# A change to a kernel

A Trainium2 kernel in raw Bass. Each change is traced through the code before it is run; then its result is given, and at the end why.

## The inputs

From the reference program:

~~~python
D_MODEL = 1024
BATCH = 1
SEQ = 512
DEPTH = 1
CHUNK = 64
Q_BLOCK = 128
PLE_DIM = 256
D_MIX = D_MODEL
D_ATTN = D_MIX // 2
D_CONV = D_MIX - D_ATTN
N_HEADS_A = 4
HEAD_DIM_V = D_ATTN // N_HEADS_A
HEAD_DIM_QK = HEAD_DIM_V // 2
CONV_WIDTH = 3
N_IN_PARTS = 8
D_IN = 4 * D_ATTN + 4 * D_CONV
EPS = 1e-6
SUBLN_EPS = 1e-5
N_META = 16
MLA_HEADS = 8
MLA_Q_RANK = 384
MLA_KV_RANK = 256
MLA_NOPE = 128
MLA_ROPE = 64
MLA_V = 128
ROPE_HALF = MLA_ROPE // 2
ROPE_THETA = 10000.0
GLA_HEADS = 4
GLA_DK = D_MODEL // 2
GLA_DV = D_MODEL
GLA_HK = GLA_DK // GLA_HEADS
GLA_HV = GLA_DV // GLA_HEADS
GLA_GATE_RANK = 16
GLA_TAU = 16.0
GLA_CHUNK = 16
PEER_HEADS = 8
PEER_NKEYS = 128
PEER_EXPERTS = PEER_NKEYS * PEER_NKEYS
PEER_QDIM = 256
PEER_HALF = PEER_QDIM // 2
PEER_TOPK = 16
PEER_BLOCK = 16
SPLITS = (MLA_Q_RANK, MLA_KV_RANK, MLA_ROPE, GLA_DK, GLA_DK, GLA_DV, GLA_GATE_RANK, GLA_DV, D_MODEL, D_MODEL)
_drawn_inputs = setup_inputs
def setup_inputs(seed=0):
    out = dict(first_inputs(seed))
    for name, value in second_inputs(seed + 1).items():
        if name != "x":
            out[name + "_2"] = value
    return out
def setup_inputs(seed=0):
    import zlib
    import numpy as np
    out = dict(_drawn_inputs(seed))
    spreads = {}
    factors = {'lambda_k1': 2.709,
     'lambda_q2': 2.903,
     'subln_gain': 3.712,
     'post_norm_gain': 2.822,
     'ple_norm_gain': 4.058,
     'norm_mix_2': 3.971,
     'mla_q_norm_2': 8.0,
     'mla_kv_norm_2': 8.0,
     'qn_nope_2': 8.0,
     'qn_pe_2': 8.0,
     'kn_nope_2': 8.0,
     'kn_pe_2': 8.0,
     'gla_b_a_2': 3.8,
     'gla_norm_2': 22.13,
     'norm_ffn_2': 25.768}
    for name, (base, spread) in spreads.items():
        noise = np.random.default_rng([zlib.crc32(name.encode()), seed]).standard_normal(out[name].shape)
        drawn = base * np.exp(spread * noise) if base else spread * noise
        out[name] = __import__('jax').numpy.asarray(drawn.astype(out[name].dtype))
    for name, factor in factors.items():
        out[name] = (out[name] * factor).astype(out[name].dtype)
    return out
~~~

## The kernel

This version passes the check below. Parts that the changes do not touch are left out, as marked.

~~~python
from contextlib import ExitStack
import numpy as np
import concourse.bass as bass
from concourse import mybir
F32 = mybir.dt.float32
BF16 = mybir.dt.bfloat16
F32R = mybir.dt.float32r
U32 = mybir.dt.uint32
ALU = mybir.AluOpType
ACT = mybir.ActivationFunctionType
AX_X = mybir.AxisListType.X
P = 128
D = 1024
KD = D // P
T = 512
TT = T // P
META = 16
TM = T + META
# ... lines 19 to 22 left out
SCALE_A = DQK ** -0.5
SLOPES = [2.0 ** (-8.0 * (h + 1) / HA) for h in range(HA)]
LAMBDA_INIT = 0.8 - 0.6
HM = 8
ROPE = 64
SCALE_M = (128 + ROPE) ** -0.5
# ... lines 29 to 31 left out
TAU = 16.0
# ... lines 33 to 38 left out
HALF = 64
# ... lines 40 to 56 left out
for _name, _n in (("ident", P), ("ones", P), ("heads64", P), ("rot", P), ("iota", P), ("dist", T),
                  ("levels", 8 * P), ("reset", TM), ("cos", TM), ("sin", TM)):
# ... lines 59 to 61 left out
VEC = {}
_at = 0
for _name, _n in (("pre", 8), ("mix", 8), ("subln", 1), ("conv", 12), ("post", 8), ("ple", 8), ("qnorm", 3),
                  ("kvnorm", 2), ("qn", 1), ("kn", 1), ("qp", 1), ("kp", 1), ("ba", 4), ("gnorm", 2),
                  ("ffn", 8), ("lam", 4), ("eps", 1), ("subeps", 1)):
# ... lines 67 to 70 left out
WEIGHTS = ([(name, 8, 256, True) for name in FRONT]
           + [(f"wo{m}", 8, 256, True) for m in range(4)] + [("ple", 2, 1024, False)]
           + [(f"pg{m}", 8, 256, True) for m in range(4)]
           + [("cq0", 8, 256, True), ("cq1", 8, 128, True), ("ckv0", 8, 128, True), ("ckv1", 8, 128, True),
              ("kpe0", 8, 128, True), ("uqn0", 3, 512, False), ("uqn1", 3, 512, False), ("uqp", 3, 512, False),
              ("ukv0", 2, 1024, False), ("ukv1", 2, 1024, False), ("gq0", 8, 256, True), ("gq1", 8, 256, True)]
# ... lines 77 to 82 left out
WSLOT = 2048
PIECE = 512
NW = 4
NU = 2
WN = {w[0]: n for n, w in enumerate(WEIGHTS)}
WAT = {}
_at = 0
for _name, _k, _n, _ in WEIGHTS:
    WAT[_name] = _at
    _at += _k * _n
SPLIT = [w[0] for w in WEIGHTS if w[3]]
UNITS_A = [(h, i) for h in range(HA) for i in range(TT)]
UNITS_M = [(h, i) for h in range(HM) for i in range(TT)]
SIDE_A = {u: (name[:-1], int(name[-1]))
# ... lines 97 to 103 stand in the diff
assert len(SIDE_M) == len(SIDES)
HALF_M = TM // 2
MF = slice(T - HALF_M, T + HALF_M)
EARLY, LATE = slice(0, ROPE), slice(P - ROPE, P)
def psum_jobs():
    jobs = [("lam",), ("ss", "n1")]
    jobs += [("q", 0), ("k", 0), ("turn",), ("v", 0)]
    jobs += [("S", 0), ("S", 1)]
    for u, (h, i) in enumerate(UNITS_A):
        if h and i == 0:
            jobs.append(("O", h - 1))
        if u in AHEAD_A:
            jobs.append(SIDE_A[u])
        jobs.append(("T", u))
        if u + 2 < len(UNITS_A):
            jobs.append(("S", u + 2))
        if u == 10:
            jobs.append(("ss", "sl0"))
        if u in SIDE_A and u not in AHEAD_A:
            jobs.append(SIDE_A[u])
    jobs.append(("O", HA - 1))
    jobs += [("wo", 0), ("ss", "sl1")]
    jobs += [("wo", m) for m in (1, 2, 3)] + [("ple", 0), ("ss", "post")] + [("ple", m) for m in (1, 2, 3)]
    jobs.append(("ss", "ple"))
# ... lines 128 to 146 stand in the diff
            jobs.append(("MO", h - 1))
        jobs.append(("MT", u))
        if u + 2 < len(UNITS_M):
            jobs.append(("MS", u + 2))
        if u in SIDE_M:
            jobs.append(SIDE_M[u])
    jobs.append(("MO", HM - 1))
    jobs.append(("z", 0))
    jobs += [("gv", 3, t) for t in range(1, TT + 1)]
    for h in range(HG):
        jobs += [("lev", h, 0), ("ta", h)] + [("lev", h, n) for n in (1, 2, 3)]
        if h + 1 < HG:
            jobs.append(("z", h + 1))
        jobs += [("lev", h, 4), ("lev", h, 5), ("oa", h), ("lev", h, 6), ("lev", h, 7), ("kd", h), ("st", h), ("go", h)]
    jobs.append(("gg", 0))
    jobs += [("ss", f"g{h}") for h in range(HG)]
# ... lines 163 to 166 left out
    jobs.append(("ss", "ffn"))
    jobs += [("pq", 0)]
    for h in range(HP):
        if h + 1 < HP:
            jobs.append(("pq", h + 1))
        jobs.append(("ps", h))
    return {key: n for n, key in enumerate(jobs)}
# ... lines 174 to 176 left out
def last_job(name):
    special = {"ple": ("ple", 3), "uqn0": ("uqn", 1), "uqn1": ("uqn", 3), "uqp": ("uqp", 1), "ukv0": ("kn", HM - 1),
               "ukv1": ("mv", TT)}
# ... lines 180 to 183 left out
NORMS = ([("n1", D, True), ("sl0", 128, False), ("sl1", 128, False), ("post", D, True), ("ple", D, True),
          ("mix", D, True), ("cq", 384, True), ("ckv", 256, False), ("kpe", 64, False)]
         + [(f"qn{m}", 128, False) for m in range(4)] + [(f"qp{m}", 64, False) for m in range(2)]
         + [(f"kn{h}", 128, False) for h in range(HM)] + [(f"g{h}", 256, False) for h in range(HG)]
         + [("ffn", D, True)])
NORM = {n[0]: k for k, n in enumerate(NORMS)}
def squared_count(name):
    return sum(n[1] != D for n in NORMS[:NORM[name] + 1])
BIG = [n[0] for n in NORMS if n[1] == D]
def build(nc, A):
    ctx = ExitStack()
    with ctx:
# ... lines 196 to 208 left out
        sqbuf = sb("sqbuf", [P, KD * TM])
        rt = sb("rt", [P, 2, 1056])
# ... lines 211 to 214 left out
        def C(name, a=0, b=None):
            at, n = CONST[name]
            return cst[:, at + a:at + (n if b is None else b)]
        def V(name, i=0):
            at, _ = VEC[name]
            return vec[:, at + i:at + i + 1]
        def view(start, *dims):
            n = int(np.prod(dims))
            assert start + n <= AREA, (start, dims)
            flat = area[:, start:start + n]
            if len(dims) == 1:
                return flat
            if len(dims) == 2:
                return flat.rearrange("p (a b) -> p a b", a=dims[0])
            return flat.rearrange("p (a b c) -> p a b c", a=dims[0], b=dims[1])
        def blocks(start, width=T):
            return area_parts[:, start:start + KD * width].rearrange("p (k t) -> p k t", k=KD)
        xs = resid[:, :, 0:T]
        hs = normed_x[:, :, 0:T]
        small_sq = [sqbuf[:, 0:1056], sqbuf[:, 1056:2112]]
        sq_hi = sqbuf[:, 2112:4224]
# ... lines 236 to 260 left out
        qn = view(0, HM, T)
        qp = view(4096, 4, T)
        kn = view(6144, HM, TM)
        mv = view(10368, TT, 1024)
# ... lines 265 to 267 left out
        ckv = view(17024, 2, TM)
# ... lines 269 to 272 left out
        kp = kp_wide[1]
        rot_tmp = view(19584, 1056)
# ... lines 275 to 365 left out
        squared = sem("squared")
        squares = sem("squares")
        rooted = sem("rooted")
        normed = sem("normed")
# ... lines 370 to 425 left out
        def pair(key):
            n = JOB[key] % NPAIR
            return ps[:, 2 * n:2 * n + 2, :]
        def flat(key):
            return pair(key).rearrange("p a b -> p (a b)")
        def when_filled(eng, key):
            eng.wait_ge(filled[JOB[key] % NPAIR], JOB[key] // NPAIR + 1)
        def when_emptied(eng, key):
            eng.wait_ge(emptied[JOB[key] % NPAIR], JOB[key] // NPAIR + 1)
        def fills(ins, key):
            ins.then_inc(filled[JOB[key] % NPAIR], 1)
        def empties(ins, key):
            ins.then_inc(emptied[JOB[key] % NPAIR], 1)
        def slot(ring, index, name):
            _, k, n, _ = WEIGHTS[WN[name]]
            return ring[:, index * WSLOT:index * WSLOT + k * n].rearrange("p (k n) -> p k n", k=k)
        def W(name):
            return slot(wring, WN[name] % NW, name)
        def W_parts(name):
            return slot(wparts, NW + SPLIT.index(name) % NU, name), slot(wparts, WN[name] % NW, name)
        def unit_scores(u):
            n = META + (UNITS_M[u][1] + 1) * P
# ... lines 448 to 454 stand in the diff
            at = 4 + 2 * (n % 2)
            return ps[:, at:at + 2, :].rearrange("p b (t n) -> p (b t) n", t=2)
        block = ctx.enter_context(nc.Block())
        @block.sync
        def _(sp):
            sp.dma_start(vec[:, :], A["vecs"]).then_inc(first_consts, 16)
            sp.dma_start(cst[:, 0:2 * P], A["consts"][:, 0:2 * P]).then_inc(first_consts, 16)
            for m in range(4):
                sp.dma_start(resid[:, 2 * m:2 * m + 2, 0:T], A["xT"][:, 2 * m:2 * m + 2, :]).then_inc(x_first[m], 16)
                part = slice(512 * m, 512 * m + 512)
                sp.dma_start(wring[:, part], A["weights"][:, part]).then_inc(w_first[m], 16)
            for g, (name, k, n, _) in enumerate(WEIGHTS):
                if g == 0:
                    continue
# ... lines 469 to 474 left out
                if name == "gq1":
                    sp.wait_ge(roped, 1)
                    sp.dma_start(kp_wide[0][EARLY, :], kp[LATE, :]).then_inc(kp_doubled, 16)
# ... lines 478 to 559 left out
        def _(pe):
            def claim(key):
                if JOB[key] >= NPAIR:
                    n = JOB[key] - NPAIR
                    pe.wait_ge(emptied[n % NPAIR], n // NPAIR + 1)
# ... lines 565 to 582 left out
            def split_arrived(name):
                pe.wait_ge(weights_split, SPLIT.index(name) + 1)
# ... lines 585 to 630 left out
            def tokens(key, name, tiles, src, k_tiles, col0, width):
                claim(key)
                arrived(name)
                out = flat(key)
                w = W(name)
                at = 0
                for t in tiles:
                    n = P if t < TT else META
                    t0 = META + t * P if t < TT else 0
                    for c in range(0, width, 512):
                        for k in range(k_tiles):
                            mm = pe.matmul(out[0:n, at:at + 512], src[:, k, t0:t0 + n],
                                           w[:, k, col0 + c:col0 + c + 512], start=(k == 0), stop=(k == k_tiles - 1))
                        at += 512
                fills(mm, key)
            def sums(name, ones, groups, width=T, rows=slice(0, P)):
                key = ("ss", name)
                claim(key)
                pe.wait_ge(squared, squared_count(name))
                sq = norm_sq(name)
                out = flat(key)
                base = MF.start if width == TM else 0
                for a, starts in enumerate(groups):
                    for at, src_at, w in pieces(width):
                        o = base + a * 512 + at
                        for n, c in enumerate(starts):
                            mm = pe.matmul(out[:, o:o + w], ones[rows, :], sq[rows, c + src_at:c + src_at + w],
                                           start=(n == 0), stop=(n == len(starts) - 1))
                fills(mm, key)
            def big_sums(name, width=T, pairs=range(4)):
# ... lines 661 to 663 left out
                sq = norm_sq(name)[:, 0:KD * width].rearrange("p (k t) -> p k t", k=KD)
                for m in pairs:
                    pe.wait_ge(squares, 4 * BIG.index(name) + m + 1)
# ... lines 667 to 672 left out
            ident, ones, heads64 = C("ident"), C("ones"), C("heads64")
# ... lines 674 to 715 left out
            def turn_root():
                claim(("turn",))
                pe.wait_ge(rooted, 1)
# ... lines 719 to 755 left out
            for u, (h, i) in enumerate(UNITS_A):
# ... lines 757 to 760 left out
                claim(("T", u))
# ... lines 762 to 764 left out
                fills(mm, ("T", u))
                if u + 2 < len(UNITS_A):
                    scores_a(u + 2)
                if u == 10:
                    sums("sl0", ones, [[0], [T]])
# ... lines 770 to 776 left out
            def mix_out(m, a, ks):
                key = ("wo", m)
                if a == 0 and ks[0] == 4:
                    claim(key)
# ... lines 781 to 787 left out
                if a == 1 and ks[-1] == 3:
                    fills(mm, key)
            conv_ks, head_ks = (4, 5, 6, 7), (0, 1, 2, 3)
            mix_out(0, 0, conv_ks)
            sums("sl1", ones, [[0], [T]])
# ... lines 793 to 810 left out
            def latent_query(c, pairs):
                key = ("cq", c)
                if pairs[0] == 0:
                    claim(key)
# ... lines 815 to 822 left out
                if pairs[-1] == 3:
                    fills(mm, key)
            big_sums("mix", TM, (0, 1, 2))
            latent_query(0, (0,))
            big_sums("mix", TM, (3,))
            latent_query(0, (1, 2, 3))
            latent_query(1, range(4))
            project_h(("ckv", 0), TM, ready=KD)
            sums("cq", ones, [[0, T, 2 * T]])
            project_h(("ckv", 1), TM)
            project_h(("kpe", 0), TM)
            sums("ckv", ones, [[0, TM]], TM)
            def rotate_key():
                claim(("rot", "kpe"))
                pe.wait_ge(normed, NORM["kpe"] + 1)
                rotated = flat(("rot", "kpe"))[:, MF]
                for at in (0, HALF_M):
                    mm = pe.matmul(rotated[:, at:at + HALF_M], C("rot")[LATE, :], kp[LATE, at:at + HALF_M],
                                   start=True, stop=True)
                fills(mm, ("rot", "kpe"))
            def project_part(name):
                kind, m = name[0:2], int(name[2:])
                if kind == "qn":
                    if m == 0:
                        pe.wait_ge(normed, NORM["cq"] + 1)
                    project(("uqn", m), f"uqn{m // 2}", (2 * (m % 2), 2 * (m % 2) + 1), cq, 3)
                elif kind == "qp":
                    project(("uqp", m), "uqp", (2 * m, 2 * m + 1), cq, 3)
                else:
                    if m == 0:
                        pe.wait_ge(normed, NORM["ckv"] + 1)
                    project(("kn", m), "ukv0", (m,), ckv, 2, TM)
            def sum_part(name):
                kind = name[0:2]
                if kind == "qn":
                    sums(name, ones, [[0], [T]])
                elif kind == "qp":
# ... lines 860 to 884 stand in the diff
                claim(key)
                if i == 0:
                    pe.wait_ge(normed, NORM[f"kn{h}"] + 1)
                if u == 0:
                    pe.wait_ge(roped, 3)
                    pe.wait_ge(kp_doubled, 16)
                out = unit_scores(u)
                nk = META + (i + 1) * P
                for at, n in ((0, HALF_M), (HALF_M, HALF_M)) if nk == TM else ((0, nk),):
                    pe.matmul(out[:, at:at + n], qn[:, h, i * P:(i + 1) * P], kn[:, h, at:at + n], start=True, stop=False)
                    mm = pe.matmul(out[:, at:at + n], qp[:, h // 2, i * P:(i + 1) * P], kp_wide[h % 2][:, at:at + n],
                                   start=False, stop=True)
                fills(mm, key)
            def side_m(key):
# ... lines 899 to 905 left out
            def outputs_m(h):
                key = ("MO", h)
                claim(key)
                when_emptied(pe, ("MT", TT * h + TT - 1))
                out = flat(key)[:, 0:T].rearrange("p (i t) -> p i t", i=TT)
                for b in range(TT):
                    pe.matmul(out[:, b:TT, :], mv[:, b, h * P:(h + 1) * P], mpt[:, b:TT, b, :],
                              start=(b == 0), stop=False)
                fills(pe.matmul(flat(key)[:, 0:T], mvm[0:META, h * P:(h + 1) * P], mptm[0:META, :],
# ... lines 915 to 917 left out
            for u, (h, i) in enumerate(UNITS_M):
                if h and i == 0:
                    outputs_m(h - 1)
                claim(("MT", u))
                pe.wait_ge(mprobs, u + 1)
                for b in range(i + 1):
                    pe.transpose(flat(("MT", u))[:, b * P:(b + 1) * P],
                                 mp[:, u % 3, META + b * P:META + (b + 1) * P], ident)
                fills(pe.transpose(flat(("MT", u))[0:META, 512:640], mp[:, u % 3, 0:META], ident), ("MT", u))
# ... lines 927 to 932 left out
            def decay_input(h):
                claim(("z", h))
                for a, n in ((0, T), (T, META)):
                    mm = pe.matmul(flat(("z", h))[:, a:a + n], wa2_sb[:, h * P:(h + 1) * P], gaT[0:16, a:a + n],
                                   start=True, stop=True)
                fills(mm, ("z", h))
            def level(h, n):
                key = ("lev", h, n)
                claim(key)
# ... lines 942 to 947 left out
                fills(mm, key)
            def gate_quarter(h, q):
                key = ("ta", h)
                m = q // 2
                if q == 0:
                    claim(key)
# ... lines 954 to 957 left out
                if q == 3:
                    fills(mm, key)
            def output_quarter(h, q):
                key = ("oa", h)
                m = q // 2
                if q == 0:
                    claim(key)
# ... lines 965 to 968 left out
                if q == 3:
                    fills(mm, key)
            when_emptied(pe, ("kpe", 0))
# ... lines 972 to 975 left out
            def decayed_keys(h):
                key = ("kd", h)
                claim(key)
# ... lines 979 to 981 left out
                fills(pe.transpose(flat(key)[0:META, 512:640], kl[0][:, T:TM], ident), key)
# ... lines 983 to 1144 left out
        def _(act):
# ... lines 1146 to 1153 left out
            def square(name, dst, src):
                k = NORM[name]
                back = 1 if (NORMS[k][2] or NORMS[k - 1][2]) else 2
                if k >= back:
                    when_filled(act, ("ss", NORMS[k - back][0]))
                act.activation(dst, src, ACT.Square).then_inc(squared, 1)
            def root(name, width, eps="eps"):
                k = NORM[name]
                if k >= 2:
                    act.wait_ge(normed, k - 1)
                when_filled(act, ("ss", name))
                r = rt[:, k % 2, 0:width]
                src = flat(("ss", name))[:, MF if width == TM and name != "mix" else slice(0, width)]
                empties(act.activation(r, src, ACT.Ln, bias=V(eps), scale=1.0 / NORMS[k][1]), ("ss", name))
                when_emptied(act, ("ss", name))
                act.activation(r, r, ACT.Exp, scale=-0.5).then_inc(rooted, 1)
            def square_two(name, m, src, width=T):
# ... lines 1171 to 1173 left out
                dst = sqbuf[:, 0:KD * width].rearrange("p (k t) -> p k t", k=KD)[:, 2 * m:2 * m + 2, :]
                act.activation(dst, src, ACT.Square).then_inc(squares, 1)
# ... lines 1176 to 1194 left out
            def round_h(turn, name, width):
                for k in range(KD):
                    if k < KD - 1:
                        act.wait_ge(norm_part, (KD - 1) * turn + k + 1)
                    else:
                        act.wait_ge(normed, NORM[name] + 1)
                    act.activation(h_upper[:, k, 0:width], normed_x[:, k, 0:width], ACT.Copy).then_inc(h_rounded_k, 1)
# ... lines 1202 to 1210 left out
            for t in range(TT):
                ins = act.activation(v_tok[:, t, 0:256], flat(("v", 0))[:, t * 256:t * 256 + 256], ACT.Copy,
                                     scale=small[:, 312 + t:313 + t])
            empties(ins, ("v", 0))
            def exps_a(u):
# ... lines 1216 to 1219 left out
                for m in range(2):
                    e = act.activation(probs[:, u % 3, m, 0:nk], probs[:, u % 3, m, 0:nk], ACT.Exp,
                                       bias=st[:, 2 + m:3 + m], scale=SCALE_A, accum_out=st[:, 4 + m:5 + m])
                e.then_inc(exp_done, 1)
            def round_pair(n, parts, k, src):
                act.wait_ge(pair_made, n + 1)
                act.activation(parts[0][:, k:k + 2, :], src[:, k:k + 2, :], ACT.Copy).then_inc(pair_rounded, 1)
            def copy_a(h):
                copy_out(("O", h), mixin[:, h, :], flat(("O", h))[:, 0:T])
            def square_heads(n):
                square(f"sl{n}", small_sq[NORM[f"sl{n}"] % 2][:, 0:1024].rearrange("p (a b) -> p a b", a=2),
# ... lines 1231 to 1233 left out
            for u, (h, i) in enumerate(UNITS_A):
# ... lines 1235 to 1241 left out
                if u == 10:
                    root("sl0", 1024, "subeps")
# ... lines 1244 to 1267 left out
            root("sl1", 1024, "subeps")
# ... lines 1269 to 1273 left out
            root("post", T)
# ... lines 1275 to 1280 left out
            root("ple", T)
            for m in range(4):
                copy_out(("pg", m), sgT[:, 2 * m:2 * m + 2, :], pair(("pg", m)), ACT.Sigmoid)
                act.wait_ge(x2_ready, m + 1)
                square_two("mix", m, resid[:, 2 * m:2 * m + 2, :], TM)
                round_gained(1, m, X2_PARTS, x2_gained)
            root("mix", TM)
            act.wait_ge(x2_stored, 64)
            round_h(1, "mix", TM)
            when_filled(act, ("ss", "mix"))
            when_emptied(act, ("cq", 0))
            act.activation(sqbuf[:, 0:2 * T].rearrange("p (a b) -> p a b", a=2), cq[:, 0:2, :], ACT.Square)
            when_emptied(act, ("cq", 1))
            square("cq", sqbuf[:, 2 * T:3 * T], cq[:, 2, :])
            def copy_tm(key, dst, rows=slice(0, P)):
                when_filled(act, key)
                act.activation(dst[rows, 0:META], flat(key)[rows, MF.start + T:MF.stop], ACT.Copy)
                empties(act.activation(dst[rows, META:TM], flat(key)[rows, MF.start:MF.start + T], ACT.Copy), key)
            copy_tm(("ckv", 0), ckv[:, 0, :])
            root("cq", T)
            copy_tm(("ckv", 1), ckv[:, 1, :])
            when_emptied(act, ("ckv", 1))
            square("ckv", norm_sq("ckv")[:, 0:2 * TM].rearrange("p (k t) -> p k t", k=2), ckv)
            when_filled(act, ("kpe", 0))
            act.activation(gaT[0:16, :], flat(("kpe", 0))[0:16, MF], ACT.Copy)
            copy_tm(("kpe", 0), kp, LATE)
            when_emptied(act, ("kpe", 0))
            square("kpe", norm_sq("kpe")[LATE, 0:TM], kp[LATE, :])
            root("ckv", TM)
            root("kpe", TM)
# ... lines 1311 to 1326 stand in the diff
                st = small[:, 64 + 8 * (u % 3):72 + 8 * (u % 3)]
                act.wait_ge(neg_max, u + 1)
                if u >= 3:
                    when_filled(act, ("MT", u - 3))
                empties(act.activation(mp[:, u % 3, 0:n], unit_scores(u), ACT.Exp, bias=st[:, 1:2],
                                       scale=SCALE_M, accum_out=st[:, 2:3]), ("MS", u))
            def copy_m(h):
                copy_out(("MO", h), ya[:, h, :], flat(("MO", h))[:, 0:T])
            def copy_gv(g, t):
                key = ("gv", g, t)
                cols = slice(256 * g, 256 * g + 256)
                if t < TT:
                    copy_out(key, gv[:, t, cols], flat(key)[:, 0:256])
                else:
                    copy_out(key, gvm[0:META, cols], flat(key)[0:META, 0:256])
            exps_m(0)
            exps_m(1)
            for u, (h, i) in enumerate(UNITS_M):
# ... lines 1345 to 1348 left out
                act.activation(mptm[0:META, i * P:(i + 1) * P], flat(key)[0:META, 512:640], ACT.Copy)
                empties(act.activation(mpt[:, i, 0:i + 1, :], flat(key)[:, 0:(i + 1) * P].rearrange(
                    "p (b t) -> p b t", b=i + 1), ACT.Copy), key)
                if u in SIDE_M:
                    key = SIDE_M[u]
                    g, m = key[0:2]
                    if g == "gq":
                        copy_out(key, gq[:, 2 * m + key[2], :], flat(key)[:, 0:T], scale=HK ** -0.5)
                    elif g == "gk":
                        copy_out(key, gk[:, m, :], flat(key)[:, MF])
# ... lines 1359 to 1363 left out
            def decay_terms(h):
# ... lines 1365 to 1371 left out
                act.activation(la, flat(key)[:, 0:TM], ACT.Identity, bias=V("ba", h))
                empties(act.activation(b, flat(key)[:, 0:TM], ACT.Abs, bias=V("ba", h)), key)
                when_emptied(act, key)
                link(act.activation(b, b, ACT.Exp, scale=-1.0))
                act.activation(b, b, ACT.Ln, bias=C("ones", 0, 1)).then_inc(zbias, 1)
# ... lines 1377 to 1381 left out
            for h in range(HG):
                b = bc[h % 2]
                for n, s in enumerate(LEVELS):
                    act.wait_ge(level_diff, 7 * h + n + 1)
                    w = wl[(n + 1) % 2].rearrange("p (b x s) -> p b x s", x=2, s=s)
                    act.activation(w[:, :, 0, :], w[:, :, 0, :], ACT.Exp, scale=-1 / TAU)
                    act.activation(w[:, :, 1, :], w[:, :, 1, :], ACT.Exp, scale=1 / TAU).then_inc(level_exp, 1)
                    if n == 0 and h:
                        copy_go(h - 1)
                    if n == 2:
# ... lines 1392 to 1394 left out
                        act.activation(qb, b[:, 0:T], ACT.Exp, scale=1 / TAU)
                        act.activation(dec[:, 0:TT], b[:, 0:T].rearrange("p (c t) -> p c t", t=P)[:, :, P - 1], ACT.Exp,
                                       scale=1 / TAU).then_inc(decays, 1)
                    if n == 3:
# ... lines 1399 to 1401 left out
                        empties(act.activation(gate_a[:, h % 2, :, :], pair(("ta", h)), ACT.Tanh, scale=0.5), ("ta", h))
# ... lines 1403 to 1405 left out
                act.activation(kl[0], kl[0], ACT.Exp, scale=1 / TAU).then_inc(kd_exp, 1)
# ... lines 1407 to 1410 left out
                act.activation(kdt[0:META, TT, :], flat(key)[0:META, 512:640], ACT.Copy)
                empties(act.activation(kdt[:, 0:TT, :].rearrange("p a b -> p (a b)"), flat(key)[:, 0:T], ACT.Copy), key)
            copy_go(HG - 1)
            when_emptied(act, ("go", HG - 1))
            def square_head(h):
                square(f"g{h}", norm_sq(f"g{h}")[:, 0:1024].rearrange("p (a b) -> p a b", a=2),
# ... lines 1417 to 1499 left out
            for g in range(BEFORE):
# ... lines 1501 to 1503 left out
                if g == BEFORE - 3:
                    act.wait_ge(soft_diff, 1)
                    act.activation(ent[:, :, 2, :], ent[:, :, 2, :], ACT.Exp).then_inc(soft_exp, 1)
# ... lines 1507 to 1539 left out
        def _(dve):
# ... lines 1541 to 1545 left out
            def inverse(name, width):
                dve.wait_ge(rooted, NORM[name] + 1)
                return rt[:, NORM[name] % 2, 0:width]
            def scale_by(dst, src, gain, r, last=None):
                ins = dve.scalar_tensor_tensor(dst, src, gain, r, ALU.mult, ALU.mult)
                if last:
                    ins.then_inc(normed, 1)
            def big_norm(name, gain, dst, src, width=T):
# ... lines 1554 to 1556 left out
                dve.wait_ge(normed, NORM[name] + 1)
# ... lines 1558 to 1579 left out
            def split_norm(turn, name, gain, width, between={}):
# ... lines 1581 to 1585 left out
                for k in range(KD):
                    ins = dve.scalar_tensor_tensor(normed_x[:, k, 0:width], resid[:, k, 0:width], V(gain, k), r,
                                                   ALU.mult, ALU.mult)
                    ins.then_inc(norm_part if k < KD - 1 else normed, 1)
# ... lines 1590 to 1599 left out
            def stats_a(u):
# ... lines 1601 to 1605 left out
                for m in range(2):
                    ins = dve.scalar_tensor_tensor(probs[:, u % 3, m, 0:nk], C("dist", T - nk, T), -SLOPES[h] / SCALE_A,
# ... lines 1608 to 1628 left out
            def conv_part(m):
                for a in (2 * m, 2 * m + 1):
                    dst = mixin[:, 4 + a, :]
                    link(dve.tensor_scalar(dst, gT[:, a, 0:T], V("conv", a), None, ALU.mult))
                    link(dve.scalar_tensor_tensor(dst, gT[:, a, 1:T + 1], V("conv", 4 + a), dst, ALU.mult, ALU.add))
                    link(dve.scalar_tensor_tensor(dst, gT[:, a, 2:T + 2], V("conv", 8 + a), dst, ALU.mult, ALU.add))
            def scale_heads(n):
                r = inverse(f"sl{n}", 1024).rearrange("p (a b) -> p a b", a=2)
                mx = mixin[:, 2 * n:2 * n + 2, :]
                scale_by(mx, mx, V("subln"), r, True)
            def gate_heads(n):
                mx = mixin[:, 2 * n:2 * n + 2, :]
                dve.wait_ge(normed, NORM[f"sl{n}"] + 1)
# ... lines 1642 to 1648 left out
            for u in range(len(UNITS_A)):
# ... lines 1650 to 1653 left out
                if u in SIDE_A:
                    g, m = SIDE_A[u]
                    if g == "u":
                        when_filled(dve, (g, m))
                        when_emptied(dve, ("c", m))
                        empties(dve.tensor_tensor(gT[:, 2 * m:2 * m + 2, 2:T + 2], cT[:, 2 * m:2 * m + 2, :],
# ... lines 1660 to 1663 left out
                    if g == "b":
# ... lines 1665 to 1667 left out
                        empties(dve.tensor_tensor(sz, sz, pair((g, m)), ALU.mult), (g, m))
# ... lines 1669 to 1693 left out
            for m in range(4):
# ... lines 1695 to 1700 left out
                gain(m, xs, "mix", x2_gained)
                split_gained(1, m, X2_PARTS, x2_gained)
            def scale_latent(c):
                r = rt[:, NORM["mix"] % 2, 0:T]
                when_filled(dve, ("cq", c))
                if c == 0:
                    ins = dve.tensor_tensor(cq[:, 0:2, :], pair(("cq", 0)), r.unsqueeze(1).to_broadcast([P, 2, T]),
                                            ALU.mult)
                else:
                    ins = dve.tensor_tensor(cq[:, 2, :], flat(("cq", 1))[:, 0:T], r, ALU.mult)
                empties(ins, ("cq", c))
            split_norm(1, "mix", "mix", TM, {3: lambda: scale_latent(0), 6: lambda: scale_latent(1)})
            when_emptied(dve, ("cq", 1))
            dve.memset(kp_wide[0][LATE, :], 0.0)
            dve.memset(kp_wide[1][EARLY, :], 0.0)
            r = inverse("cq", T)
            for k in range(3):
                scale_by(cq[:, k, :], cq[:, k, :], V("qnorm", k), r, k == 2)
            r = inverse("ckv", TM)
            for k in range(2):
                scale_by(ckv[:, k, :], ckv[:, k, :], V("kvnorm", k), r, k == 1)
            scale_by(kp[LATE, :], kp[LATE, :], V("kp")[LATE, :], inverse("kpe", TM)[LATE, :], True)
            def rope(n, key, dst, turned, cos, sin, tmp):
                if n:
                    dve.wait_ge(roped, n)
                when_filled(dve, key)
                empties(dve.tensor_tensor(tmp, turned, sin, ALU.mult), key)
                link(dve.tensor_tensor(dst, dst, cos, ALU.mult))
                when_emptied(dve, key)
                dve.tensor_tensor(dst, dst, tmp, ALU.add).then_inc(roped, 1)
# ... lines 1731 to 1737 stand in the diff
                        r[:, 0:1024].rearrange("p (a b) -> p a b", a=2))
            def copy_part(name):
# ... lines 1740 to 1748 stand in the diff
                if t < TT:
# ... lines 1750 to 1770 stand in the diff
                st = small[:, 64 + 8 * (u % 3):72 + 8 * (u % 3)]
                key = ("MS", u)
                when_filled(dve, key)
                link(dve.memset(unit_scores(u)[0:CHUNK, META + nk - CHUNK:META + nk], NEG))
                link(dve.tensor_reduce(st[:, 0:1], unit_scores(u), AX_X, ALU.max))
                dve.tensor_scalar(st[:, 1:2], st[:, 0:1], -SCALE_M, None, ALU.mult).then_inc(neg_max, 1)
            stats_m(0)
            stats_m(1)
            def probs_m(u):
                n = (UNITS_M[u][1] + 1) * P + META
                st = small[:, 64 + 8 * (u % 3):72 + 8 * (u % 3)]
                when_emptied(dve, ("MS", u))
                link(dve.reciprocal(st[:, 3:4], st[:, 2:3]))
                dve.tensor_scalar(mp[:, u % 3, 0:n], mp[:, u % 3, 0:n], st[:, 3:4], None, ALU.mult).then_inc(mprobs, 1)
# ... lines 1785 to 1790 left out
            def level_difference(h, n):
                s = LEVELS[n - 1]
                b = bc[h % 2][:, 0:T].rearrange("p (b x) -> p b x", x=2 * s)
                mid = b[:, :, s - 1:s].to_broadcast([P, T // (2 * s), 2 * s])
# ... lines 1795 to 1797 left out
            def mask(n):
                return C("levels", n * P, (n + 1) * P).unsqueeze(1).to_broadcast([P, TT, P])
            def choose(h, n):
                key = ("lev", h, n)
                when_filled(dve, key)
                src = flat(key)[:, 0:T].rearrange("p (c t) -> p c t", c=TT)
                if n == 0:
                    if h:
                        when_filled(dve, ("go", h - 1))
                    empties(dve.tensor_tensor(att, src, mask(0), ALU.mult), key)
                else:
                    when_emptied(dve, ("lev", h, n - 1))
                    empties(dve.copy_predicated(att, mask(n).bitcast(U32), src), key)
            when_emptied(dve, ("gk", HG - 1))
            def cumulate(h):
# ... lines 1813 to 1815 left out
                dve.tensor_tensor_scan(b, C("reset"), la, 0.0, ALU.mult, ALU.add).then_inc(cumulated, 1)
# ... lines 1817 to 1824 left out
            for h in range(HG):
# ... lines 1826 to 1843 left out
                dve.tensor_tensor(kl[0][:, 0:T].rearrange("p (c t) -> p c t", c=TT),
                                  b4[:, :, P - 1:P].to_broadcast([P, TT, P]), b4, ALU.subtract)
                dve.tensor_tensor(kl[0][:, T:TM], b[:, TM - 1:TM].to_broadcast([P, META]), b[:, T:TM],
# ... lines 1847 to 1854 left out
                empties(dve.scalar_tensor_tensor(mixT[:, 2 * h:2 * h + 2, :], gate_a[:, h % 2, :, :], 1.0, pair(("oa", h)),
# ... lines 1856 to 1861 left out
                for c in range(1, TT):
                    ins = dve.scalar_tensor_tensor(state[:, c, :], state[:, c - 1, :], dec[:, c - 1:c],
# ... lines 1864 to 1866 left out
                empties(ins, key)
            for h in range(HG):
                r = inverse(f"g{h}", T)
                for e in range(2):
                    scale_by(oT[:, 2 * h + e, :], oT[:, 2 * h + e, :], V("gnorm", e), r, e == 1)
            dve.wait_ge(normed, NORM[f"g{HG - 1}"] + 1)
# ... lines 1873 to 1902 left out
            for k in range(KD):
                ins = dve.scalar_tensor_tensor(hs[:, k, :], xs[:, k, :], V("ffn", k), r, ALU.mult, ALU.mult)
# ... lines 1905 to 1933 left out
            for h in range(HP):
# ... lines 1935 to 1942 left out
                for lo, hi, at, n in ((0, 4, 0, TOPK), (4, TOPK, CA, 4)):
                    ins = dve.tensor_tensor(cand[:, :, at:at + (hi - lo) * n].rearrange("p t (a b) -> p t a b", b=n),
# ... lines 1945 to 1949 left out
                ins = dve.tensor_tensor(ent[:, :, 2, heads], best, best[:, :, 0:1].to_broadcast([P, TT, TOPK]),
# ... lines 1951 to 1976 left out
            for t in range(TT):
                e3 = ent[:, t, 2, :].rearrange("p (h k) -> p h k", h=HP)
                ins = dve.tensor_tensor(e3, e3, bsum[:, t, :].unsqueeze(2).to_broadcast([P, HP, TOPK]), ALU.mult)
            ins.then_inc(entries, 1)
            def one_hots(n):
                q = n % 4
                tokens = slice(4 * n, 4 * n + 4)
# ... lines 1984 to 1995 left out
            def add_quad(n):
# ... lines 1997 to 1999 left out
                dst = stage[:, piece % 2, :].rearrange("p (j t) -> p t j", t=HALF)
# ... lines 2001 to 2004 left out
            def split_u(g, piece):
# ... lines 2006 to 2009 left out
                ins = dve.tensor_tensor(u_hl[g % 2][1][:, k, :], u_raw3[g % 2][:, k, :], u_hl[g % 2][0][:, k, :],
# ... lines 2011 to 2056 left out
        def _(pool):
            pool.wait_ge(first_consts, 32)
            def split_group(i):
                name = SPLIT[i]
                g = WN[name]
                _, k, n, _ = WEIGHTS[g]
# ... lines 2063 to 2075 left out
                for d in parts:
                    ins = nc.gpsimd.tensor_tensor(low[:, d, :], W(name)[:, d, :], up[:, d, :], ALU.subtract)
                ins.then_inc(weights_split, 1)
            def lower_first(i):
                name = SPLIT[i]
                up, low = W_parts(name)
                for m in range(4):
# ... lines 2083 to 2089 left out
                    ins = nc.gpsimd.tensor_tensor(low[:, k, :], W(name)[:, k, :], up[:, k, :], ALU.subtract)
# ... lines 2091 to 2097 left out
            def weigh_places(h):
                i4 = topi.rearrange("p (t a) k -> p t a k", a=2)
                for a in range(2):
                    pool.wait_ge(places_hot, 2 * h + a + 1)
                    places = hot_places[a].rearrange("p (t k) n -> p t k n", t=TT)
                    nc.gpsimd.tensor_tensor(places, places, i4[:, :, a, :].unsqueeze(2)
                                            .to_broadcast([P, TT, TOPK, TOPK]), ALU.mult).then_inc(places_weighed, 1)
            def split_u(g):
                pool.wait_ge(u_rounded, g + 1)
                for k in range(KD):
                    ins = nc.gpsimd.tensor_tensor(u_hl[g % 2][1][:, k, :], u_raw3[g % 2][:, k, :],
# ... lines 2109 to 2125 left out
def tables():
# ... lines 2127 to 2134 left out
    rot = np.zeros((P, P), np.float32)
# ... lines 2136 to 2159 left out
def kernel(**inputs):
# ... lines 2161 to 2191 left out
    part = {}
    def cut(name, m, width=256):
# ... lines 2194 to 2230 left out
    A, ins = {}, {}
# ... lines 2232 to 2241 left out
~~~

## The check

Each version is built for the chip and then run in the instruction-level simulator with its race detector on. The run must end, and the outputs must be finite and agree with the reference within bounds. A version can fail by a data race, a semaphore race, a deadlock, NaN or inf, wrong values, a read of memory that it has not written, or a refusal by the build. The simulator fills memory that was never written with NaN and refuses most reads of bytes that still belong to an earlier tile.

## Change 1, to the kernel above

~~~diff
--- before.py
+++ after.py
@@ -97,7 +97,10 @@
           for u, name in zip((0, 1, 2, 3, 4, 5, 6, 7, 8, 9, 11, 13, 15), FRONT[3:])}
 AHEAD_A = (0, 11, 13, 15)
 PARTS = [f"qn{m}" for m in range(4)] + [f"qp{m}" for m in range(2)] + [f"kn{h}" for h in range(HM)]
-VALUES_AT = {f"kn{t + 2}": t for t in range(TT + 1)}
+PART_GROUPS = [PARTS[n:n + 2] for n in range(0, len(PARTS), 2)]
+ROTATE_AT = 4
+VALUES_AT = {4: 0, 5: 1, 6: 2}
+LAST_VALUES = (3, 4)
 SIDES = ([("gq", m, a) for m in (0, 1) for a in (0, 1)] + [("gk", h) for h in range(HG)]
          + [("gv", g, t) for g in range(3) for t in range(TT + 1)] + [("gv", 3, 0)])
 SIDE_M = dict(zip([u for u in range(len(UNITS_M)) if UNITS_M[u][1]], SIDES))
@@ -128,19 +131,21 @@
     jobs += [("pg", m) for m in range(4)]
     jobs.append(("ss", "mix"))
     jobs += [("cq", 0), ("cq", 1), ("ckv", 0), ("ss", "cq"), ("ckv", 1), ("kpe", 0), ("ss", "ckv")]
-    for n, name in enumerate(PARTS):
-        jobs.append(({"qn": "uqn", "qp": "uqp", "kn": "kn"}[name[0:2]], int(name[2:])))
-        if n == 0:
-            jobs.append(("ss", "kpe"))
-        if n >= 1:
-            jobs.append(("ss", PARTS[n - 1]))
-        if n == 1:
+    for g, names in enumerate(PART_GROUPS):
+        for name in names:
+            jobs.append(({"qn": "uqn", "qp": "uqp", "kn": "kn"}[name[0:2]], int(name[2:])))
+            if name == PARTS[0]:
+                jobs.append(("ss", "kpe"))
+        if g:
+            jobs += [("ss", name) for name in PART_GROUPS[g - 1]]
+        if g == 1:
             jobs.append(("rot", "kpe"))
-        if n >= 3 and PARTS[n - 3][0:2] == "qp":
-            jobs.append(("rot", int(PARTS[n - 3][2:])))
-        if name in VALUES_AT:
-            jobs.append(("mv", VALUES_AT[name]))
-    jobs.append(("ss", PARTS[-1]))
+        if g == ROTATE_AT:
+            jobs += [("rot", 0), ("rot", 1)]
+        if g in VALUES_AT:
+            jobs.append(("mv", VALUES_AT[g]))
+    jobs += [("ss", name) for name in PART_GROUPS[-1]]
+    jobs += [("mv", t) for t in LAST_VALUES]
     jobs += [("MS", 0), ("MS", 1)]
     for u, (h, i) in enumerate(UNITS_M):
         if h and i == 0:
@@ -448,7 +453,11 @@
             return flat(("MS", u))[:, MF] if n == TM else flat(("MS", u))[:, 0:n]
         def part_job(name):
             return {"qn": "uqn", "qp": "uqp", "kn": "kn"}[name[0:2]], int(name[2:])
+        part_sq = [sqbuf[:, 1056:2112], sqbuf[:, 0:1056], sqbuf[:, 2112:3168], sqbuf[:, 3168:4224]]
+        part_rt = [rt[:, 0, :], rt[:, 1, :], view(21376, 1056), view(22432, 1056)]
         def norm_sq(name):
+            if name in PARTS:
+                return part_sq[PARTS.index(name) % 4]
             k = NORM[name]
             return sqbuf if NORMS[k][2] else small_sq[k % 2]
         def spread_out(n):
@@ -860,25 +869,32 @@
                     sums(name, heads64, [[0], [T]])
                 else:
                     sums(name, ones, [[0]], TM)
-            for n, name in enumerate(PARTS):
-                project_part(name)
-                if n == 0:
-                    sums("kpe", heads64, [[0]], TM, LATE)
-                if n >= 1:
-                    sum_part(PARTS[n - 1])
-                if n == 1:
+            def rotate_queries(m):
+                key = ("rot", m)
+                claim(key)
+                pe.wait_ge(normed, NORM[f"qp{m}"] + 1)
+                for a in range(2):
+                    mm = pe.matmul(pair(key)[:, a, :], C("rot"), qp[:, 2 * m + a, :], start=True, stop=True)
+                fills(mm, key)
+            for g, names in enumerate(PART_GROUPS):
+                for name in names:
+                    project_part(name)
+                    if name == PARTS[0]:
+                        sums("kpe", heads64, [[0]], TM, LATE)
+                if g:
+                    for name in PART_GROUPS[g - 1]:
+                        sum_part(name)
+                if g == 1:
                     rotate_key()
-                if n >= 3 and PARTS[n - 3][0:2] == "qp":
-                    m = int(PARTS[n - 3][2:])
-                    claim(("rot", m))
-                    pe.wait_ge(normed, NORM[f"qp{m}"] + 1)
-                    for a in range(2):
-                        mm = pe.matmul(pair(("rot", m))[:, a, :], C("rot"), qp[:, 2 * m + a, :], start=True, stop=True)
-                    fills(mm, ("rot", m))
-                if name in VALUES_AT:
-                    t = VALUES_AT[name]
-                    tokens(("mv", t), "ukv1", (t,), ckv, 2, 0, 1024)
-            sum_part(PARTS[-1])
+                if g == ROTATE_AT:
+                    rotate_queries(0)
+                    rotate_queries(1)
+                if g in VALUES_AT:
+                    tokens(("mv", VALUES_AT[g]), "ukv1", (VALUES_AT[g],), ckv, 2, 0, 1024)
+            for name in PART_GROUPS[-1]:
+                sum_part(name)
+            for t in LAST_VALUES:
+                tokens(("mv", t), "ukv1", (t,), ckv, 2, 0, 1024)
             def scores_m(u):
                 h, i = UNITS_M[u]
                 key = ("MS", u)
@@ -1311,16 +1327,35 @@
             def square_part(name):
                 key = part_job(name)
                 sq = norm_sq(name)
+                n = PARTS.index(name)
+                when_filled(act, ("ss", PARTS[n - 4] if n >= 4 else ("ckv", "kpe", "mix", "mix")[n]))
                 when_filled(act, key)
                 if name[0:2] == "kn":
-                    square(name, sq[:, 0:TM], flat(key)[:, MF])
+                    ins = act.activation(sq[:, 0:TM], flat(key)[:, MF], ACT.Square)
                 else:
-                    square(name, sq[:, 0:1024].rearrange("p (a b) -> p a b", a=2), pair(key))
-            for n, name in enumerate(PARTS):
-                square_part(name)
-                if n >= 1:
-                    root(PARTS[n - 1], TM if PARTS[n - 1][0:2] == "kn" else 1024)
-            root(PARTS[-1], TM)
+                    ins = act.activation(sq[:, 0:1024].rearrange("p (a b) -> p a b", a=2), pair(key), ACT.Square)
+                ins.then_inc(squared, 1)
+            def roots(names):
+                for name in names:
+                    n = PARTS.index(name)
+                    key = ("ss", name)
+                    width = TM if name[0:2] == "kn" else 1024
+                    act.wait_ge(normed, NORM[PARTS[n - 4] if n >= 4 else "kpe"] + 1)
+                    when_filled(act, key)
+                    src = flat(key)[:, MF] if width == TM else flat(key)
+                    empties(act.activation(part_rt[n % 4][:, 0:width], src, ACT.Ln, bias=V("eps"),
+                                           scale=1.0 / NORMS[NORM[name]][1]), key)
+                for name in names:
+                    n = PARTS.index(name)
+                    r = part_rt[n % 4][:, 0:TM if name[0:2] == "kn" else 1024]
+                    when_emptied(act, ("ss", name))
+                    act.activation(r, r, ACT.Exp, scale=-0.5).then_inc(rooted, 1)
+            for g, names in enumerate(PART_GROUPS):
+                for name in names:
+                    square_part(name)
+                if g:
+                    roots(PART_GROUPS[g - 1])
+            roots(PART_GROUPS[-1])
             def exps_m(u):
                 h, i = UNITS_M[u]
                 n = (i + 1) * P + META
@@ -1731,7 +1766,7 @@
             def part(name):
                 kind, m = name[0:2], int(name[2:])
                 key = part_job(name)
-                r = rt[:, NORM[name] % 2, :]
+                r = part_rt[PARTS.index(name) % 4]
                 if kind == "kn":
                     return kn[:, m, :], flat(key)[:, MF], r[:, 0:TM]
                 return ((qn if kind == "qn" else qp)[:, 2 * m:2 * m + 2, :], pair(key),
@@ -1740,9 +1775,8 @@
                 dst, src, _ = part(name)
                 dve.wait_ge(squared, squared_count(name))
                 empties(dve.tensor_copy(dst, src), part_job(name))
-            copy_part(PARTS[0])
-            rope(0, ("rot", "kpe"), kp[LATE, :], flat(("rot", "kpe"))[LATE, MF], C("cos")[LATE, :], C("sin")[LATE, :],
-                 rot_tmp[LATE, 0:TM])
+            for name in PART_GROUPS[0]:
+                copy_part(name)
             def copy_values(t):
                 key = ("mv", t)
                 when_filled(dve, key)
@@ -1750,21 +1784,31 @@
                     empties(dve.tensor_copy(mv[:, t, :], flat(key)), key)
                 else:
                     empties(dve.tensor_copy(mvm[0:META, :], flat(key)[0:META, :]), key)
-            for n, name in enumerate(PARTS):
-                if name in VALUES_AT:
-                    copy_values(VALUES_AT[name])
-                if n + 1 < len(PARTS):
-                    copy_part(PARTS[n + 1])
-                dst, _, r = part(name)
-                inverse(name, TM)
-                when_emptied(dve, part_job(name))
-                scale_by(dst, dst, V(name[0:2]), r, True)
-                if n >= 2 and PARTS[n - 2][0:2] == "qp":
-                    b = int(PARTS[n - 2][2:])
-                    rope(b + 1, ("rot", b), qp[:, 2 * b:2 * b + 2, :], pair(("rot", b)),
-                         C("cos", META, TM).unsqueeze(1).to_broadcast([P, 2, T]),
-                         C("sin", META, TM).unsqueeze(1).to_broadcast([P, 2, T]),
-                         rot_tmp[:, 0:1024].rearrange("p (a b) -> p a b", a=2))
+            def scale_parts(names):
+                for name in names:
+                    dst, _, r = part(name)
+                    dve.wait_ge(rooted, NORM[name] + 1)
+                    when_emptied(dve, part_job(name))
+                    scale_by(dst, dst, V(name[0:2]), r, True)
+            for g, names in enumerate(PART_GROUPS):
+                if g in VALUES_AT:
+                    copy_values(VALUES_AT[g])
+                if g + 1 < len(PART_GROUPS):
+                    for name in PART_GROUPS[g + 1]:
+                        copy_part(name)
+                else:
+                    copy_values(LAST_VALUES[0])
+                if g == 0:
+                    rope(0, ("rot", "kpe"), kp[LATE, :], flat(("rot", "kpe"))[LATE, MF], C("cos")[LATE, :],
+                         C("sin")[LATE, :], rot_tmp[LATE, 0:TM])
+                scale_parts(names)
+                if g == ROTATE_AT - 1:
+                    for b in range(2):
+                        rope(b + 1, ("rot", b), qp[:, 2 * b:2 * b + 2, :], pair(("rot", b)),
+                             C("cos", META, TM).unsqueeze(1).to_broadcast([P, 2, T]),
+                             C("sin", META, TM).unsqueeze(1).to_broadcast([P, 2, T]),
+                             rot_tmp[:, 0:1024].rearrange("p (a b) -> p a b", a=2))
+            copy_values(LAST_VALUES[1])
             def stats_m(u):
                 h, i = UNITS_M[u]
                 nk = (i + 1) * P
~~~

### Trace

1. The hunks in order.
 - Constants: `PART_GROUPS` has seven pairs, `ROTATE_AT = 4`, `VALUES_AT` is keyed by group, and `LAST_VALUES = (3, 4)`.
 - `psum_jobs`: the PSUM job order is rebuilt per group.
 - Buffers: `part_sq` has four quarters of `sqbuf`. `part_rt` has two `rt` rows plus `view(21376, 1056)` and `view(22432, 1056)`. `norm_sq` picks by part index mod 4.
 - PE: grouped projections, sums, rotations and values.
 - ACT: `square_part` has its own waits, and `roots` does the Lns of a group and then its Exps.
 - DVE: `part` uses `part_rt`; copies, ropes, scales and value copies are reordered.
 - Semaphores touched: `filled`, `emptied`, `squared`, `rooted`, `normed`, `roped`.

2. Does PE execute jobs in the numbered order? Counting from `uqn0` = 0, the numbers are: ss kpe 1, uqn1 2, uqn2 3, uqn3 4, ss qn0 5, ss qn1 6, rot kpe 7, uqp0 8, uqp1 9, ss qn2 10, ss qn3 11, kn0 12, kn1 13, ss qp0 14, ss qp1 15, kn2 16, kn3 17, ss kn0 18, ss kn1 19, rot0 20, rot1 21, mv0 22, kn4 23, kn5 24, ss kn2 25, ss kn3 26, mv1 27, kn6 28, kn7 29, ss kn4 30, ss kn5 31, mv2 32, ss kn6 33, ss kn7 34, mv3 35, mv4 36, MS0 37. The PE loop calls in the same order, `sums("kpe", ...)` falling between uqn0 and uqn1. Every job has a filler.

3. Does every claim complete? With two banks a pair and eight banks, `NPAIR` is taken as 4, so job n needs job n-4 emptied.
 - First trips: uqn3 (4) needs uqn0 emptied. `copy_part(qn0)` needs its square, which waits for ss ckv (-1) and uqn0. ss qn1 (6) needs uqn1 copied, and its square waits for ss kpe (1). rot kpe (7) needs uqn2 copied, which DVE does in g=0 before `rope(0, ...)`. DVE also copies qn3 (4) before that rope. Job 7 therefore does not depend on the rope.
 - Then uqp1 (9) needs ss qn0 emptied. ACT runs squares qn2 and qn3, then `roots` on 5 and 6, all below 7. ss qn3 (11) needs rot kpe emptied by the rope, whose job 7 is filled.

4. Middle trips.
 - kn0 (12) needs uqp0 copied. DVE first scales qn0 and qn1, whose roots are available.
 - kn2 (16) needs kn0 copied in DVE g=2, after scales qn2 and qn3, rooted from jobs 10 and 11.
 - rot0 (20) needs kn2 copied and qp0 scaled. DVE scales qp0 in g=2 and copies kn2 and kn3 at the start of g=3.
 - rot1 (21) needs kn3 copied.
 - mv0 (22) needs ss kn0 emptied by `roots` in ACT g=4, after squares kn2 and kn3 (16, 17).
 - DVE's ropes 1 and 2 come at the end of g=3 and need only 20 and 21.
 - kn5 (24) and ss kn2 (25) need those ropes' `empties`, with nothing circular.

5. Last trips.
 - ss kn3 (26) needs mv0, copied at the start of DVE g=4.
 - mv1 (27) needs kn4 copied in the same group.
 - kn7 (29) needs ss kn2 emptied, by ACT after squares kn4 and kn5; that root waits for qp0 normed, long done.
 - ss kn5 (31) needs mv1, copied in g=5 after scales kn2 and kn3.
 - mv2 (32) needs kn6, and ss kn6 (33) needs kn7, both copied in g=5.
 - ss kn7 (34) needs ss kn4 rooted, whose ACT wait is normed kn0.
 - mv4 (36) needs mv2, copied in DVE g=6 before mv3 and before the kn6 scale. The scale needs jobs 33 and 34, both below 36.
 - MS0 needs ss kn6 emptied. The whole chain runs through.

6. Can a square overwrite data that PE still reads? `NORM` gives ckv 7 and kpe 8, so ckv squares occupy 1056:2112 and kpe 0:1056. `part_sq[0]` is the ckv half and qn0 waits on `("ss","ckv")`; `part_sq[1]` is the kpe half and qn1 waits on kpe. Quarters 2 and 3 were last written for the full-width mix (4224 words), and both wait on `mix`. From n=4 the wait names PARTS[n-4], the previous user. cq squares cover 0:1536; ss cq (-4) precedes the ckv wait. Closed by the new `when_filled` line.

7. Do the counters still match? Each part increments `squared` once in PARTS order, as `squared_count` assumes. `roots` increments `rooted` once per name in order, so `dve.wait_ge(rooted, NORM[name] + 1)` is exact. `scale_parts` increments `normed` in order. `roped` reaches 1, 2, 3, as `scores_m` wants. The copy waits for the square of its own part, so ACT and DVE do not read that PSUM pair together.

8. Are the inverse roots safe? qn0's Ln writes `rt[:, 0, :]`, last read for kpe. qn1's writes row 1, last read for ckv. Both wait for kpe's `normed` (9). From n=4 the wait is the scale of n-4, the last reader. Each Exp waits for its Ln through `when_emptied(act, ("ss", name))`; the Trainium skill's VectorE page reports stale same-engine reads after a write with no semaphore between two consecutive ops, for ScalarE's accumulator output too.

9. Does the changed parity break the next phase? g0 has NORM 23 and its root writes `rt[:, 1, :]`, while kn7 (n=13) now also uses row 1. `root` there waits only for `normed` 22, and kn7 makes 23. Is that a race? `scores_m` for head 7 waits on `NORM["kn7"] + 1` before filling MS jobs, and ACT's head-7 exps wait for `neg_max`, raised by DVE only after those are filled. That precedes `root("g0")`, so the access is ordered. For squares, g0 writes 1056:2112 with back 2, waiting on ss kn6, whose quarter is that half. g1 waits on ss kn7, whose quarter is 0:1056. Closed.

10. Are the ropes and `mv` intact? `rot_tmp` is reused only after `dve.wait_ge(roped, n)`. `qp` is scaled in g=2 and its rotation is filled before the rope rewrites it. The kpe rope waits for a PE job that itself waited on kpe's `normed`. `kp_doubled` still follows `roped` 1. mv4 is copied before `stats_m(0)` on the same DVE queue, and later claims need its `empties`; the first MO comes four units on.

11. Do the new area views collide? `rot_tmp` ends at 19584 + 1056 = 20640, below 21376; the views end at 23488. `view` asserts that this fits `AREA`, whose value is left out, as are the neighbours' addresses (lines 269 to 365). The printed views `qn`, `qp`, `kn`, `mv` and `ckv` all end by 18080. If `mp` lay there, its first write by `exps_m(0)` follows `neg_max`, raised after all scales. A live buffer such as `gaT` cannot be excluded from the printed lines.

12. Are widths and operands legal? `part_rt` entries are 1056 wide and parts use 1024 or 528. The Square and Ln activations read PSUM, the Exps read SBUF, and all write SBUF fp32. `sums` reads offsets 0 and 512, or one run of 528, inside the quarter. `last_job` keys `("kn", 7)` and `("mv", 4)` still exist and only move later, ahead of side work.

13. Weighing: no printed line yields a cycle or an unordered access. The riskiest new accesses are the root buffers: the first reuse closes with the wait on `normed` of n-4, and the row swap at g0 closes through the head-7 scores. The residual doubt is the unseen layout around 21376. The forecast is a pass.

Verdict before the run: it passes the check (chance of passing: 85 in 100).

### Result

The version passed the check.

## Why change 1 passed

A near version deadlocked:

~~~text
DeadlockException: Deadlock detected!
simulate(): machine quiescent with 8 timeline(s) still parked — deadlock:
  Core 0: PE waits for ACT, ACT waits for PE.
  Core 0: PE is stuck at I-2499 (EventSemaphore, just before kernel.py:849): emptied2 (Sem124) is 20 and must be >= 21. ACT I-13404 (Activation, kernel.py:1346) would add 1, but comes 7 instructions after I-13395, where ACT is stuck; 56 more instructions would add to it.
  Core 0: ACT is stuck at I-13395 (Activation, kernel.py:1336): filled3 (Sem121) is 21 and must be >= 22. PE I-2509 (Matmult, kernel.py:589) would add 1, but comes 9 instructions after I-2499, where PE is stuck; 55 more instructions would add to it.
[cut]
~~~

From that version to this one:

~~~diff
--- before.py
+++ after.py
@@ -1778,6 +1778,4 @@
             for name in PART_GROUPS[0]:
                 copy_part(name)
-            rope(0, ("rot", "kpe"), kp[LATE, :], flat(("rot", "kpe"))[LATE, MF], C("cos")[LATE, :], C("sin")[LATE, :],
-                 rot_tmp[LATE, 0:TM])
             def copy_values(t):
                 key = ("mv", t)
@@ -1801,4 +1799,7 @@
                 else:
                     copy_values(LAST_VALUES[0])
+                if g == 0:
+                    rope(0, ("rot", "kpe"), kp[LATE, :], flat(("rot", "kpe"))[LATE, MF], C("cos")[LATE, :],
+                         C("sin")[LATE, :], rot_tmp[LATE, 0:TM])
                 scale_parts(names)
                 if g == ROTATE_AT - 1:
~~~

The easiest place to break was the first rope on DVE. Counted from `("lam",)` as job 0, uqn2 is 82, `("rot", "kpe")` is 86 and uqp0 is 87. `claim` for 86 needs job 82 emptied, and `copy_part("qn2")` on DVE does that. With `rope(0, ...)` before the loop, DVE waited in it for job 86 ahead of that copy, while PE could not fill 86.

The passing version puts `if g == 0: rope(0, ...)` after `for name in PART_GROUPS[g + 1]: copy_part(name)`, so uqn2 and uqn3 are emptied first.

The message fits. PE stands just before `mm = pe.matmul(rotated...` needing emptied2 >= 21, which is 82 // 4 + 1. ACT needs filled3 >= 22, which is 87 // 4 + 1: it is at the square of qp0. The ACT increment that the message offers is likely the Ln of ss qn3 (job 90, also pair 2). It belongs to a later turn; the missing one is DVE's copy of qn2. DVE's own line is likely in the cut part.

The rule comes from the code: an in-order engine that empties job n-4 must do so before it waits for job n. The new buffers hold through `when_filled` on the `ss` job of part n-4, which reads its squares, and `wait_ge(normed, ...)` on its scale.

The trace in hindsight. The forecast was right. Step 3 decided it: "rot kpe (7) needs uqn2 copied, which DVE does in g=0 before" the rope, the exact order by which the near version differs. Step 12 is false in one point that does not touch the verdict: `("kn", 7)` moves earlier in the job order, from relative 34 to 29, and only `("mv", 4)` moves later, from 33 to 36. Recounted: relative 3 and 7 are jobs 82 and 86; g0 has NORM 23 and uses `rt` row 1, as kn7 does.

Step 3 took `NPAIR` as 4 from the bank count. The near run's sem values 21 and 22 agree with 4.

Step 11 rested on left-out lines for `AREA` and for the neighbours of 21376. The pass settles the fit and shows no collision in the simulator. A chip run is not run.

To carry over. When jobs sharing a ring of PSUM pairs are regrouped, check for each wait on a filled job n that the same engine's emptying of job n minus the ring size stands earlier in its program.
